# A change to a kernel

A Trainium2 kernel in Tile. Each change is traced through the code before it is run; then its result is given, and at the end why.

## The inputs

From the reference program:

~~~python
D_MODEL = 1024
BATCH = 1
SEQ = 1024
DEPTH = 1
CHUNK = 64
MIX_WIDTH = D_MODEL
ATTN_WIDTH = MIX_WIDTH // 2
N_HEADS = 8
HEAD_DIM = ATTN_WIDTH // N_HEADS
POOL_WIDTH = MIX_WIDTH - ATTN_WIDTH
POOL_WINDOWS = (2, 4, 8, 16)
N_POOL_GROUPS = len(POOL_WINDOWS)
POOL_GROUP = POOL_WIDTH // N_POOL_GROUPS
IN_WIDTH = 3 * ATTN_WIDTH + N_HEADS + POOL_WIDTH
D_FF = -(-(8 * D_MODEL) // (3 * 256)) * 256
Q_BLOCK = 128
EPS = 1e-6
kernel_name = "fox_pool_hybrid_block"
_drawn_inputs = setup_inputs
def setup_inputs(seed: int = 0) -> dict:
    key = jax.random.key(seed)
    ks = jax.random.split(key, 13)
    f32 = jnp.float32
    nrm = lambda k, shape, scale: jax.random.normal(k, shape, f32) * scale
    return {
        "x": jax.random.normal(ks[0], (BATCH, SEQ, D_MODEL), f32),
        "norm1_g": 1.0 + nrm(ks[1], (DEPTH, D_MODEL), 0.05),
        "w_in": nrm(ks[2], (DEPTH, D_MODEL, IN_WIDTH), D_MODEL ** -0.5),
        "b_forget": 2.0 + nrm(ks[3], (DEPTH, N_HEADS), 0.5),
        "w_pool": nrm(ks[4], (DEPTH, N_POOL_GROUPS, POOL_GROUP, POOL_GROUP), POOL_GROUP ** -0.5),
        "pool_scale": 1.0 + nrm(ks[5], (DEPTH, POOL_WIDTH), 0.1),
        "w_out": nrm(ks[6], (DEPTH, MIX_WIDTH, D_MODEL), MIX_WIDTH ** -0.5),
        "norm2_g": 1.0 + nrm(ks[7], (DEPTH, D_MODEL), 0.05),
        "w_gate": nrm(ks[8], (DEPTH, D_MODEL, D_FF), D_MODEL ** -0.5),
        "w_up": nrm(ks[9], (DEPTH, D_MODEL, D_FF), D_MODEL ** -0.5),
        "w_down": nrm(ks[10], (DEPTH, D_FF, D_MODEL), D_FF ** -0.5),
        "final_g": 1.0 + nrm(ks[11], (D_MODEL,), 0.05),
    }
def setup_inputs(seed=0):
    import zlib
    import numpy as np
    out = dict(_drawn_inputs(seed))
    spreads = {}
    factors = {}
    for name, (base, spread) in spreads.items():
        noise = np.random.default_rng([zlib.crc32(name.encode()), seed]).standard_normal(out[name].shape)
        drawn = base * np.exp(spread * noise) if base else spread * noise
        out[name] = __import__('jax').numpy.asarray(drawn.astype(out[name].dtype))
    for name, factor in factors.items():
        out[name] = (out[name] * factor).astype(out[name].dtype)
    return out
~~~

## The kernel

This version passes the check below. Parts that the changes do not touch are left out, as marked.

~~~python
from contextlib import ExitStack, contextmanager
import concourse.bass as bass
import concourse.tile as tile
from concourse import mybir
from concourse.masks import make_identity
from concourse._compat import with_exitstack
F32 = mybir.dt.float32
R = mybir.dt.float32r
AF = mybir.ActivationFunctionType
ALU = mybir.AluOpType
PSUM = bass.MemoryType.PSUM
DRAM = bass.MemoryType.DRAM
P = 128
S = 1024
D = 1024
NT = S // P
ND = D // P
H = 8
HD = 64
# ... lines 20 to 27 left out
NG = NF // 2
EPS = 1e-6
BIG = 1e38
# ... lines 31 to 53 left out
):
    nc = tc.nc
    xf, of = x[0], out[0]
# ... lines 57 to 64 left out
    dram = ctx.enter_context(tc.tile_pool(name="dram", bufs=1, space=DRAM))
    wpool = ctx.enter_context(pool("wpool", "right"))
# ... lines 67 to 74 left out
    def bank(name, tag, bufs, n=1):
        shape = [P, 512] if n == 1 else [P, n, 512]
        return ps_pool[1].tile(shape, F32, tag=tag, bufs=bufs, name=name)
# ... lines 78 to 83 left out
    nc.gpsimd.affine_select(
# ... lines 85 to 88 left out
        fill=BIG,
# ... lines 90 to 100 left out
    def split(hi, lo, src, eng=nc.vector):
        mark["hi"] = nc.scalar.activation(out=hi, in_=src, func=AF.Copy)
        return eng.tensor_tensor(out=lo, in0=src, in1=f32(hi), op=ALU.subtract)
# ... lines 104 to 111 left out
    def rms_rows(pl, src, gb, dst, name, spare=False, junk=None):
# ... lines 113 to 134 left out
    def mm3(ps, lh, ll, rh, rl, start, stop, read_open=False):
        kw = dict(skip_group_check=read_open)
        nc.tensor.matmul(ps, lh, rh, start=start, stop=False, **kw)
        nc.tensor.matmul(ps, lh, rl, start=False, stop=False, **kw)
        mark["mm"] = nc.tensor.matmul(ps, ll, rh, start=False, stop=stop, **kw)
    def wsplit(pl, src, name, tags=("wh", "wl"), nb=2, eng=nc.vector):
        wr = wpool.tile([P, 1024], F32, tag="wr", bufs=2, name=f"r_{name}")
# ... lines 142 to 151 left out
    def page_tiles(to, name):
        pl, tags, nb = to[0], to[1] if len(to) > 1 else ("wh", "wl"), to[2] if len(to) > 2 else 2
        if len(tags) == 1:
            both = pl.tile([P, 2, 1024], R, tag=tags[0], bufs=nb, name=f"hl_{name}")
            return both[:, 0, :], both[:, 1, :]
        return tuple(pl.tile([P, 1024], R, tag=t, bufs=nb, name=f"{x}_{name}") for x, t in zip("hl", tags))
# ... lines 158 to 168 left out
    def vsplit(ps, tt, p0):
        for k in range(2):
            src = ps[:, k * P : (k + 1) * P].rearrange("p (h e) -> p h e", e=HD)
# ... lines 172 to 176 left out
    with pool("early", "right") as ep:
# ... lines 178 to 204 left out
        for tt in range(2, NT):
# ... lines 206 to 250 left out
        def spread_norm(tt, rstd):
            for hs, spread in zip(HALVES, spreads):
                ins = nc.vector.scalar_tensor_tensor(
# ... lines 254 to 257 left out
        def row_rms(tt, before=()):
# ... lines 259 to 262 left out
        def first_rows():
# ... lines 264 to 269 left out
            with behind(mark["gcol"]):
                square = nc.vector.tensor_tensor_reduce(
                    out=junk[:, h1], in0=x0[:, h1], in1=x0[:, h1], scale=1.0 / D, scalar=EPS,
                    op0=ALU.mult, op1=ALU.add, accum_out=sums[1],
                )
            rstd = ep.tile([P, 1], F32, tag="rstd", bufs=4, name="rstd_a0")
            with behind(square):
                nc.vector.tensor_tensor(out=sums[0], in0=sums[0], in1=sums[1], op=ALU.add)
# ... lines 278 to 302 left out
        for tt in range(NT):
            xn = xts[tt]
            if tt > 1:
# ... lines 306 to 313 left out
                if tt == SPREAD_ROWS - 1:
                    for hs, spread in zip(HALVES, spreads):
                        nc.scalar.activation(out=gb[:, hs], in_=spread, func=AF.Copy)
            copies.append(transpose_split(xn, hTh, hTl, tt, f"a{tt}", ("t", 4)) if tt else None)
            ts = slice(tt * P, (tt + 1) * P)
            ps = bank(f"v01_{tt}", "s", 4)
            terms = [(c, k) for c in range(ND) for k in ("hh", "hl", "lh")] if tt else FIRST_ROW
            for n, (c, k) in enumerate(terms):
                nc.tensor.matmul(
                    ps[:, :VF], (hTl if k == "lh" else hTh)[:, c, ts], (wvl if k == "hl" else wvh)[:, c, :],
# ... lines 324 to 326 left out
            nc.vector.tensor_tensor(out=fl[:, tt, :], in0=ps[:, VW:VF], in1=bfb, op=ALU.add)
        with tc.issue_after(mark["rstd"].ins):
            nc.gpsimd.dma_start(out=pscale, in_=pool_scale[0].rearrange("(g p) -> p g", p=P))
        def ft(name):
            return ep.tile([P, NT, H], F32, name=name)
        fa, fe, fz, fz2, fs, fm = (ft(n) for n in ("fa", "fe", "fz", "fz2", "fs", "fm"))
# ... lines 333 to 335 left out
        nc.vector.tensor_scalar(out=fz2, in0=fe, scalar1=2.0, scalar2=None, op0=ALU.add)
# ... lines 337 to 339 left out
        nc.vector.tensor_scalar(
            out=fs, in0=fz2, scalar1=1.0 / 17, scalar2=1.0 / 15, op0=ALU.mult, op1=ALU.add
        )
        for n in range(13, 0, -2):
            nc.vector.tensor_tensor(out=fs, in0=fs, in1=fz2, op=ALU.mult)
            nc.vector.tensor_scalar(out=fs, in0=fs, scalar1=1.0 / n, scalar2=None, op0=ALU.add)
        nc.vector.tensor_tensor(out=fs, in0=fs, in1=fz, op=ALU.mult)
        nc.vector.tensor_scalar(out=fm, in0=fl, scalar1=0.0, scalar2=None, op0=ALU.min)
        nc.vector.scalar_tensor_tensor(
            out=fs, in0=fs, scalar=-2.0, in1=fm, op0=ALU.mult, op1=ALU.add
        )
        def decay():
            lfT = []
            for a in range(2):
                lfT.append(bank(f"lf{a}", "t", 4))
                for tt in range(4):
                    nc.tensor.transpose(lfT[a][0:H, tt * P : (tt + 1) * P], fs[:, 4 * a + tt, :], ident)
            def row(name, dt=F32):
                return ep.tile([P, S], dt, tag="x", bufs=4, name=name)[0:H, :]
# ... lines 359 to 363 left out
            for a in range(2):
                nc.vector.tensor_tensor_scan(
                    cc[:, a * 512 : (a + 1) * 512], lfT[a][0:H, :], zero,
                    0.0 if a == 0 else cc[:, 511:512], ALU.add, ALU.add,
                )
            split(chl[0], chl[1], cc)
            for n in range(2):
                chl.append(row(("nhi", "nlo")[n], R))
                nc.scalar.activation(out=chl[2 + n], in_=f32(chl[n]), func=AF.Copy, scale=-1.0)
            rows = [one, one, f32(chl[2]), f32(chl[3]), f32(chl[0]), f32(chl[1]), one, one]
            for n, row in enumerate(rows):
                (nc.sync if row is one else nc.gpsimd).dma_start(out=augd[:, n, :], in_=row)
        def mix(g):
            (ph, pl), (wph, wpl) = phl[g], wps[g]
            for tb in range(2):
                ts = slice(tb * 512, (tb + 1) * 512)
                ps = bank(f"m{g}_{tb}", *(("s", 4) if g > 1 else rotate("tp", 2)))
                mm3(ps, wph, wpl, ph[:, ts], pl[:, ts], True, True)
                if g > 1:
                    mo = e2(f"mo{g}_{tb}")[:, 0:512]
                else:
                    mo = ap_.tile([P, 512], F32, tag="th", bufs=4, name=f"mo{g}_{tb}")
                nc.scalar.activation(out=mo, in_=ps, func=AF.Copy, scale=pscale[:, g : g + 1])
                nc.sync.dma_start(out=mixd[NPAIR + g, :, ts], in_=mo)
        us, pfs, phl, wps = {}, {}, {}, {}
        def group_project(g, mid=None):
            with tc.issue_after(copies[NT - 1 if g < 3 else NT - 3].ins):
                wh, wl = wsplit(wpool, w_in_r[:, :, U0 + g * P : U0 + (g + 1) * P], f"u{g}", eng=nc.gpsimd)
# ... lines 392 to 396 left out
            with tc.issue_after(copies[NT - 1].ins):
                split(*wps[g], wpr, nc.gpsimd)
            u = us[g] = e2(f"u{g}")
            nc.vector.memset(u[:, 0:HALO], 0.0)
            for tb in range(2):
                ts = slice(tb * 512, (tb + 1) * 512)
                ps = bank(f"u{g}_{tb}", "s", 4)
                for c in range(ND):
                    mm3(ps, wh[:, c, :], wl[:, c, :], hTh[:, c, ts], hTl[:, c, ts], c == 0, c == ND - 1)
                nc.scalar.activation(out=u[:, HALO + tb * 512 : HALO + (tb + 1) * 512], in_=ps, func=AF.Copy)
                if mid and tb == 0:
                    mid()
        def group_pool(g, eng):
            u, w = us[g], WINDOWS[g]
            prev, d = u, 1
            while d < w:
# ... lines 413 to 415 left out
                eng.tensor_tensor(
                    out=nxt[:, HALO:], in0=prev[:, HALO:], in1=prev[:, HALO - d : HALO + S - d], op=ALU.add
# ... lines 418 to 420 left out
            nc.vector.scalar_tensor_tensor(
                out=pf[:, HALO:S], in0=prev[:, 2 * HALO :], scalar=1.0 / w, in1=u[:, 2 * HALO :],
# ... lines 423 to 434 left out
        def group_split(g, tiles):
            phl[g] = [t[:, 0:S] for t in tiles]
            split(*phl[g], pfs[g][:, 0:S])
        def early_split(g):
            group_split(g, [e2(f"ph{g}", R), e2(f"pl{g}", R)])
        pf01 = vpool.tile([P, 2, S], F32, tag="vc", bufs=1, name="pf01")
# ... lines 441 to 446 left out
        group_project(0, lambda: mix(3))
        group_pool(1, nc.vector)
        early_split(2)
        mix(2)
# ... lines 451 to 456 left out
    late_g = pool("attn", "right")
    ap_ = late_g.__enter__()
    stacks = {}
    def stack(name, j):
        return ap_.tile([P, S], R, tag=f"st{j}", bufs=6, name=name)
    def project(p, between=None):
        wqk = {}
        for kind in range(2):
            c0 = kind * AW + PAIR[p] * P
            wqk[kind] = [chunk(t, P) for t in wsplit(wpool, w_in_r[:, :, c0 : c0 + P], f"qk{kind}_{p}")]
        for kind in range(2):
# ... lines 468 to 471 left out
            if staged:
                lows = wpool.tile([P, 2, 512], R, tag="wr", bufs=2, name=f"lo{kind}_{p}")
# ... lines 474 to 481 left out
            for tb in range(2):
                ts = slice(tb * 512, (tb + 1) * 512)
                ps = bank(f"qk{kind}_{p}_{tb}", "m", 2)
                for c in range(ND):
                    mm3(ps, wh[:, c, :], wl[:, c, :], hTh[:, c, ts], hTl[:, c, ts], c == 0, c == ND - 1)
                    if c < ND - 1:
                        yield
                hi = ap_.tile([P, 512], R, tag="hi", bufs=2, name=f"hi{kind}_{p}_{tb}")
                nc.scalar.activation(out=hi, in_=ps, func=AF.Copy, scale=sc)
                if staged:
                    nc.vector.scalar_tensor_tensor(
                        out=lows[:, tb, :], in0=ps, scalar=sc, in1=f32(hi), op0=ALU.mult, op1=ALU.subtract
                    )
                for j in range(2):
                    js = slice(j * HD, (j + 1) * HD)
                    upper, lower = one[j][HD : 2 * HD, ts], two[j][0:HD, ts]
                    nc.sync.dma_start(out=f32(one[j][0:HD, ts]), in_=f32(hi[js, :]))
                    nc.sync.dma_start(out=f32((lower, upper)[kind]), in_=f32(hi[js, :]))
# ... lines 500 to 502 left out
                    else:
                        nc.vector.scalar_tensor_tensor(
                            out=low, in0=ps[js, :], scalar=sc, in1=f32(hi[js, :]), op0=ALU.mult, op1=ALU.subtract
                        )
                yield
    def project_v23():
# ... lines 509 to 511 left out
        for a in range(2):
            hl = wsplit(
                wpool, w_in_r[:, a * 4 : (a + 1) * 4, V_THEN : V_THEN + VW], f"v23_{a}"
            )
            wv.append([chunk(t, VW) for t in hl])
        for tt in range(NT):
            ts = slice(tt * P, (tt + 1) * P)
            ps = bank(f"v23_{tt}", "m", 2)
            for c in range(ND):
                wh, wl = wv[c // 4]
                mm3(
                    ps[:, :VW], hTh[:, c, ts], hTl[:, c, ts], wh[:, c % 4, :], wl[:, c % 4, :],
# ... lines 524 to 530 left out
    def scores(h, i):
# ... lines 532 to 535 left out
        ts = slice(i * P, (i + 1) * P)
        pr = ap_.tile([P, n], F32, tag=f"pr{i}", bufs=1, name=f"p{h}_{i}")
        mn = 3e38
        pieces = -(-n // 512)
        for n0 in range(0, n, n // pieces):
            n1 = n0 + n // pieces
            z = bank(f"z{h}_{i}_{n0}", *rotate("z", 3))[:, : n1 - n0]
            nc.tensor.matmul(z, q1[:, ts], k1[:, n0:n1], start=True, stop=False)
            nc.tensor.matmul(z, q2[0 : HD + AUG, ts], k2[0 : HD + AUG, n0:n1], start=False, stop=True)
            now = ap_.tile([P, 1], F32, tag="mn", bufs=8, name=f"mn{h}_{i}_{n0}")
            nc.vector.tensor_tensor_reduce(
                out=pr[:, n0:n1], in0=z, in1=wmask[:, S - n + n0 : S - n + n1], scale=1.0, scalar=mn,
                op0=ALU.add, op1=ALU.min, accum_out=now,
            )
            mn = now
        rs = ap_.tile([P, 1], F32, tag="rs", bufs=4, name=f"rs{h}_{i}")
        nc.scalar.activation(out=pr[:, :n], in_=pr[:, :n], func=AF.Exp, scale=-1.0, bias=mn, accum_out=rs)
        rr = ap_.tile([P, 1], F32, tag="rr", bufs=4, name=f"rr{h}_{i}")
# ... lines 554 to 558 left out
    def turn(h, sb, pc):
        spare = (h, sb) == (H - 1, NSB - 1) and pc > 1
        tp = bank(f"tp{h}_{sb}_{pc}", *(rotate("z", 3) if spare else rotate("tp", 2)))
# ... lines 562 to 569 left out
        th = ap_.tile([P, 512], R, tag="th", bufs=4, name=f"th{h}_{sb}_{pc}")
        tl = ap_.tile([P, 512], R, tag="tl", bufs=4, name=f"tl{h}_{sb}_{pc}")
        nc.scalar.activation(out=th[:, :w], in_=tp[:, :w], func=AF.Copy)
        nc.vector.tensor_tensor(out=tl[:, :w], in0=tp[:, :w], in1=f32(th[:, :w]), op=ALU.subtract)
        return spans, th, tl
    def values(h, sb, po, piece):
        p, j = divmod(h, 2)
        spans, th, tl = piece
        for s, o, first in spans:
            wd = (2 - first) * P
            for part in (th, tl):
                mark["pv"] = nc.tensor.matmul(
                    po[:, first * P : 2 * P], vt[p][:, s, j, :], part[:, o : o + wd],
                    start=(s == 0 and part is th), stop=(s == 2 * sb + 1 and part is tl),
                )
    def combine(h, sb, po):
# ... lines 586 to 588 left out
        at = ap_.tile([P, 256], F32, tag="at", bufs=2, name=f"at{h}_{sb}")
        nc.scalar.activation(out=at[mine, :], in_=po[other, 0:256], func=AF.Copy)
        nc.vector.tensor_tensor(out=at[mine, :], in0=po[mine, 0:256], in1=at[mine, :], op=ALU.add)
        nc.sync.dma_start(out=mixd[p, mine, sb * 256 : (sb + 1) * 256], in_=at[mine, :])
    NSB = NT // 2
    jobs = [(h, sb) for h in range(H) for sb in range(NSB)]
    AHEAD = {0: [], 1: [], 2: [], 3: []}
    def job_steps(n):
# ... lines 597 to 603 left out
        po = bank(f"po{h}_{sb}", "po", 1)
        steps = []
        held = []
        def tr(pc):
            held.append(turn(h, sb, pc))
        def pv(pc):
            values(h, sb, po, held[pc])
# ... lines 611 to 617 left out
        while t_steps or z_steps:
            if t_steps:
                steps.append(t_steps.pop(0))
            k = -(-len(z_steps) // max(1, len(t_steps)))
            for _ in range(k if t_steps else len(z_steps)):
                steps.append(z_steps.pop(0))
# ... lines 624 to 626 left out
    def attend(p, fill, counts, drain=True, events={}):
        if p == 0:
            for t in [(0, 0), (0, 1)]:
                begun.add(t)
                scores(*t)
        done = 0
        total = sum(counts)
        for n in range(2 * NSB):
            for do in events.get(n, []):
                do()
            steps = job_steps(2 * NSB * p + n)
            quota = counts[n]
            given = 0
            for k, step in enumerate(steps):
                for f in step:
                    f()
                want = quota * (k + 1) // len(steps)
                while given < want and next(fill, StopIteration) is not StopIteration:
                    given += 1
        if drain:
            for _ in fill:
                pass
    for n, _ in enumerate(project(0)):
        if n in (1, 9):
            g = 1 if n == 1 else 0
            group_split(g, [stack(f"ph{g}", 0), stack(f"pl{g}", 1)])
        if n in (7, 15):
            mix(1 if n == 7 else 0)
    def both(*gens):
        for g in gens:
            yield from g
    def page_source(kind, c):
        row = (PAIR[c] if c < NPAIR else c) * P
        return mixd[c] if kind == "mix" else w_out[0, row : row + P, :]
    sumd = {(kind, i): dram.tile([P, 4, 512], F32, name=f"sumd_{kind}{i}") for kind in ("mix", "wo") for i in range(2)}
    rounds = [("wo", 0), ("wo", 1), ("mix", 0), ("mix", 1)]
    quarters = {}
    def quarter_load(r):
        kind, i = rounds[r]
        t = quarters[r] = vpool.tile([P, 4, 512], F32, tag="vc", bufs=1, name=f"quarters{r}")
        for k in range(2):
            dst = t[:, 2 * k : 2 * k + 2, :].rearrange("p a e -> p (a e)")
            nc.sync.dma_start(out=dst, in_=page_source(kind, NPAIR + 2 * k + i))
    def quarter_sums(r):
        q0, q1, q2, q3 = (quarters[r][:, n, :] for n in range(4))
        def go(out, in0, in1, op=ALU.subtract):
            nc.gpsimd.tensor_tensor(out=out, in0=in0, in1=in1, op=op)
        if rounds[r][0] == "mix":
            go(q3, q1, q3, ALU.add)
            go(q1, q0, q1)
            go(q0, q3, q0)
            go(q2, q2, q0)
        else:
            go(q0, q1, q0)
            go(q1, q3, q1)
            go(q3, q3, q0)
            go(q2, q2, q3)
    def quarter_store(r):
        nc.sync.dma_start(out=sumd[rounds[r]], in_=quarters[r])
    def side(job):
        r, k = divmod(job, 3)
        return [lambda: (quarter_load, quarter_sums, quarter_store)[k](r)]
    attend(0, project(1), [5, 4, 4, 3, 8, 6, 6, 0], events={n: side(n) for n in range(8)})
    attend(
        1, both(project(2), project_v23()), [10, 7, 6, 8, 10, 8, 12, 0], events={n: side(8 + n) for n in range(4)}
    )
    W, VB, VC = (wpool,), (vpool, ("vb",), 1), (vpool, ("vc",), 1)
    ST0, ST1 = (ap_, ("st0", "st0"), 6), (ap_, ("st1", "st1"), 6)
    raw_pages, operands = {}, {}
    QUARTER = dict(
# ... lines 697 to 722 stand in the diff
    xw = ctx.enter_context(pool("xw"))
    XW = (("r1", 2), ("r0", 2), ("s1", 1), ("s2", 1), ("s3", 1), ("s4", 1))
    def xw_tile(tag, name, shape=None):
        return xw.tile(list(shape or (P, dict(XW)[tag], 1024)), F32, tag=tag, bufs=1, name=name)
    def xw_rows(order, name):
        rows, left = {}, list(order)
        for tag, n in XW:
            t = xw_tile(tag, f"{name}_{tag}")
            for k in range(n):
                rows[left.pop(0)] = t[:, k, :]
        return rows
    x2 = xw_rows([tt for a in range(NT // 2) for tt in (a, a + NT // 2)], "x2")
    junk2 = xw.tile([P, D], mybir.dt.bfloat16, name="junk2")
    x2d = [dram.tile([P, D], F32, name=f"x2d{tt}") for tt in range(NT)]
    def x2_load(tt):
        nc.sync.dma_start(out=x2[tt], in_=xf[tt * P : (tt + 1) * P, :])
    op_g = pool("outp")
    op = op_g.__enter__()
    row_banks = [("m", 2)]
    row_count = [0]
    def rows2(lhs, rhs, tt, name):
        ts = slice(tt * P, (tt + 1) * P)
        for hf in range(2):
            hs = slice(hf * 512, (hf + 1) * 512)
            ps = bank(f"{name}_{tt}_{hf}", *row_banks[row_count[0] % len(row_banks)])
            row_count[0] += 1
            for n, ((lh, ll), (rh, rl)) in enumerate(zip(lhs, rhs)):
                mm3(ps, lh[:, ts], ll[:, ts], rh[:, hs], rl[:, hs], n == 0, n == len(lhs) - 1)
# ... lines 751 to 844 stand in the diff
    def mix_halves(c):
        raw = vpool.tile([P, 2, 1024], F32, tag="va", bufs=1, name=f"r_mix{c}")[:, 0, :]
        hi, lo = page(("wr", "wr"), f"mix{c}")
        halves = [slice(a * 512, (a + 1) * 512) for a in range(2)]
        for hs in halves:
            nc.sync.dma_start(out=raw[:, hs], in_=mixd[c][:, hs])
        for hs in halves:
            split(hi[:, hs], lo[:, hs], raw[:, hs])
        return hi, lo
    last["lhs"].append(mix_halves(3))
    gb2 = wmask
    nc.sync.dma_start(out=gb2, in_=norm2_g[0].partition_broadcast(P))
    def last_row(tt):
        for hf, _ in enumerate(rows2(last["lhs"], last["rhs"], tt, "o2")):
            hs = slice(hf * 512, (hf + 1) * 512)
            mark["store", tt, hf] = nc.sync.dma_start(out=x2d[tt][:, hs], in_=x2[tt][:, hs])
    normed = {}
    def norm2(tt):
        return rms_rows(stat, x2[tt], gb2, x2[tt], f"b{tt}", junk=junk2)
    def norm2_aside(tt):
        ss = stat.tile([P, 1], F32, tag="ss", bufs=4, name=f"ss_b{tt}")
        nc.scalar.activation(out=junk2, in_=x2[tt], func=AF.Square, accum_out=ss)
        rstd = inv_rms(stat, ss, f"b{tt}")
        normed[tt] = [wk_tile("h", 10, f"nx{tt}_{a}") for a in range(2)]
        for a, t in enumerate(normed[tt]):
            hs = slice(a * 512, (a + 1) * 512)
            ins = nc.vector.scalar_tensor_tensor(
                out=t, in0=x2[tt][:, hs], scalar=rstd, in1=gb2[:, hs], op0=ALU.mult, op1=ALU.mult
            )
        return ins
    next(fill)
# ... lines 876 to 881 stand in the diff
    blk_g = pool("blk", "right")
    blk = blk_g.__enter__()
    KEYS = ("b11", "b21", "t2", "t3", "t1", "b22", "t4")
    IN_V = dict(b22h="va", t4h="vb", t4l="vc")
    def blk_tile(key, shape, dt, name):
        pl, tag = (vpool, IN_V[key]) if key in IN_V else (blk, key)
        return pl.tile(shape, dt, tag=tag, bufs=1, name=name)
    wgu = [w[0].rearrange("(c p) f -> p c f", p=P) for w in (w_gate, w_up)]
    BANKS = dict(zip([(c, n) for c in ("c1", "c2", "c3") for n in range(2)], ("z0", "z1", "z2", "tp0", "tp1", "po")))
    tbank = {}
    TURNS = dict(zip(ORDER, ("c3", "c2", "c1", "c3", "c1", "c2", "c3")))
    def turn2(tt):
        for a in range(2):
            at = (BANKS[TURNS[tt], a], 1) if tt != ORDER[-1] else ("m", 2)
            z = tbank[tt, a] = bank(f"tr{a}_b{tt}", *at)
            row = normed[tt][a] if tt in normed else x2[tt][:, a * 512 : (a + 1) * 512]
            for c in range(4):
                cs = slice(c * P, (c + 1) * P)
                mark["turn", tt] = nc.tensor.transpose(z[:, cs], row[:, cs], ident)
    def place(key, a, src, eng):
        ts = slice(a * P, (a + 1) * P)
        hi, lo = (t[:, :, ts] for t in blocks[key])
        return split(hi, lo, src.rearrange("p (c t) -> p c t", t=P), eng)
    def upper_blocks(a):
        place("b11", a, tbank[a, 0], nc.vector)
        place("b21", a, tbank[a, 1], nc.vector)
        for n in range(2):
            nc.scalar.activation(out=x2[a][:, n * 512 : (n + 1) * 512], in_=tbank[a, n], func=AF.Copy)
    def lower_steps(b):
        a = b - NT // 2
        b12, b22 = tbank[b, 0], tbank[b, 1]
        t1, t4 = x2[a][:, 0:512], x2[a][:, 512:D]
        t2, t3 = x2[b][:, 0:512], x2[b][:, 512:D]
        eng = nc.vector if b in ORDER[-2:] else nc.gpsimd
        def sub(out, in0, in1):
            return lambda: nc.vector.tensor_tensor(out=out, in0=in0, in1=in1, op=ALU.subtract)
        def copied():
            nc.scalar.activation(out=t3, in_=b12, func=AF.Copy)
            return sub(t3, b22, t3)()
        def block(key, src, eng):
            return lambda: place(key, a, src, eng)
        return dict(
            t1=sub(t1, b12, t1), t2=sub(t2, b22, t1), t3=copied, t4=sub(t4, t4, t2),
            T1=block("t1", t1, eng), T2=block("t2", t2, eng), T3=block("t3", t3, eng), T4=block("t4", t4, eng),
            B=block("b22", b22, nc.vector),
# ... lines 927 to 931 left out
    def turned_blocks(tt):
        (upper_blocks if tt < NT // 2 else lower_blocks)(tt)
    FIRST = ("P1", "P2", "P6", "P5", "P7", "P3", "P4")
    PRODUCTS = ("P1", "P2", "P6", "P7", "P5", "P3", "P4")
    BLOCK = dict(P1="b11", P2="b21", P6="t2", P7="t3", P5="t1", P3="b22", P4="t4")
    BANK = dict(P1="c1", P6="c1", P5="c1", P3="c1", P2="c2", P7="c3", P4="c3")
    FRESH = ("P1", "P2", "P7")
    CLOSING = ("P2", "P3", "P4")
    pages = {}
    count = [0]
    banks = {}
    def gu_page(name, src, raw=None):
        n = count[0]
        count[0] += 1
        hi, lo = page((("wh", "wl"), ("wh", "wl"), ("wr", "wr"))[n % 3], name)
        h2, l2 = (t.rearrange("p (g e) -> p g e", g=2) for t in (hi, lo))
        if raw:
            r = vpool.tile([P, 2, 1024], F32, tag=raw, bufs=1, name=f"r_{name}")[:, :, 0:512]
            for g in range(2):
                nc.sync.dma_start(out=r[:, g, :].rearrange("p (c e) -> p c e", e=P), in_=src[g])
            src = r
        if isinstance(src, list):
            for g in range(2):
                mark["page"] = split(h2[:, g, :], l2[:, g, :], src[g])
        else:
            mark["page"] = split(h2, l2, src, nc.gpsimd if raw else nc.vector)
        return hi, lo
    def product(j, k, n, cs=range(ND // 2)):
        if k in FRESH and 0 in cs:
            banks[BANK[k], n] = bank(f"gu{j}_{k}{n}", BANKS[BANK[k], n], 1)
        ps = banks[BANK[k], n]
        bh, bl = blocks[BLOCK[k]]
        wh, wl = pages[j, k]
        for c in cs:
            ws = slice(n * 512 + c * P, n * 512 + (c + 1) * P)
            mm3(
                ps, wh[:, ws], wl[:, ws], bh[:, c, :], bl[:, c, :],
                k in FRESH and c == 0, k in CLOSING and c == ND // 2 - 1, True,
            )
    src = [w[:, 0:4, 0:P] for w in wgu]
    pages[0, "P1"] = gu_page("gu0_P1", src, raw="vc")
    blocks = {k: [blk_tile(k + x, [P, ND // 2, 512], R, f"{k}{x}") for x in "hl"] for k in KEYS}
    raws = {}
    def gu_raw(j, f, halves=(0, 1)):
        if 0 in halves:
            raws[j, f] = xw_tile(f"r{f if j else 1 - f}", f"r{f}_{j}")
        f0 = (2 * j + f) * P
        cs = slice(halves[0] * 4, halves[-1] * 4 + 4)
        for n in range(2):
            dst = raws[j, f][:, n, :].rearrange("p (c e) -> p c e", e=P)
            nc.sync.dma_start(out=dst[:, cs, :], in_=wgu[n][:, cs, f0 : f0 + P])
    for n, tt in enumerate(ORDER):
        if n:
            last_row(tt)
            if n < NT - 1:
# ... lines 987 to 994 left out
    with tc.issue_after(mark["mm"].ins):
        product(0, "P1", 0)
    turn2(ORDER[-2])
    with tc.issue_after(mark["turn", ORDER[-2]].ins):
        product(0, "P1", 1)
# ... lines 1000 to 1004 left out
    def gu_parts(j):
        r0, r1 = raws[j, 0], raws[j, 1]
        return r0[:, :, 0:512], r0[:, :, 512:1024], r1[:, :, 0:512], r1[:, :, 512:1024]
    def gu_sums(j):
# ... lines 1009 to 1011 left out
        g(out=s1, in0=a21, in1=a22, op=ALU.add)
# ... lines 1013 to 1015 left out
        return dict(P1=a11, P2=a12, P6=s2, P7=s3, P5=s1, P3=s4, P4=a22)
    a11, a12, a21, a22 = gu_parts(0)
    s1, s2 = ([wk_tile("h", 10, f"s{i}_0{n}") for n in range(2)] for i in (1, 2))
    operands = {0: dict(P1=a11, P2=a12, P6=s2, P5=s1, P4=a22)}
    def first_page(k):
        pages[0, k] = gu_page(f"gu0_{k}", operands[0][k])
        return mark["page"]
    def sum1(n):
        return nc.vector.tensor_tensor(out=s1[n], in0=a21[:, n, :], in1=a22[:, n, :], op=ALU.add)
    def sum2(n):
        return nc.vector.tensor_tensor(out=s2[n], in0=s1[n], in1=a11[:, n, :], op=ALU.subtract)
    def sum3():
        s3 = operands[0]["P7"] = [wk_tile("h", 10, f"s3_0{n}") for n in range(2)]
        for n in range(2):
            ins = nc.vector.tensor_tensor(out=s3[n], in0=a11[:, n, :], in1=a21[:, n, :], op=ALU.subtract)
        return ins
    def sum4(n):
        s4 = operands[0].setdefault("P3", [])
# ... lines 1034 to 1037 left out
    def behind(do):
        def run():
            with tc.issue_after(mark["hi"].ins):
                return do()
        return run
    b6, b7 = ORDER[-2:]
    order = [
        lambda: first_page("P2"), step(b6, "t1"), step(b6, "t2"), lambda: norm2_aside(b7),
        lambda: sum1(0), lambda: sum1(1), step(b6, "T2"), lambda: sum2(0), lambda: sum2(1),
        lambda: turn2(b7), step(b7, "t1"), step(b7, "t2"), lambda: first_page("P6"), step(b7, "T2"),
        lambda: first_page("P5"), behind(step(b6, "T1")), behind(step(b7, "T1")),
        step(b6, "t3"), step(b6, "B"), step(b6, "T3"), step(b7, "t3"), step(b7, "B"), step(b7, "T3"),
        sum3, lambda: first_page("P7"), step(b6, "t4"), step(b7, "t4"), lambda: sum4(0), lambda: sum4(1),
        lambda: first_page("P3"), step(b6, "T4"), step(b7, "T4"),
        lambda: first_page("P4"),
    ]
    at = None
    for do in order:
        with tc.issue_after(at.ins) if at else ExitStack():
            ins = do()
        if ins is not None and ins.ins.engine == mybir.EngineType.DVE:
            at = ins
    snaps = {}
    def snap(j, key, n):
        tag = ("h", 10) if (j, key) == (0, "sU4") else ("su" if key == "sU2" else "sp", 2)
        t = snaps[j, key, n] = wk_tile(*tag, f"sn{j}_{key}{n}")
        nc.scalar.activation(out=t, in_=banks["c1", n], func=AF.Copy)
# ... lines 1065 to 1071 left out
    def corner(j, name, key, src, to):
        h = feature(j, name, to)
        q = wk_tile("q", 2, f"q{name}_{j}")
        if key is None:
            nc.scalar.activation(out=q, in_=banks[src, 0], func=AF.Silu)
            nc.vector.tensor_tensor(out=h, in0=banks[src, 1], in1=q, op=ALU.mult)
        else:
            nc.vector.tensor_tensor(out=q, in0=banks[src, 0], in1=snaps.pop((j, key, 0)), op=ALU.add)
            nc.scalar.activation(out=q, in_=q, func=AF.Silu)
            nc.vector.tensor_tensor(out=h, in0=banks[src, 1], in1=snaps.pop((j, key, 1)), op=ALU.add)
            nc.gpsimd.tensor_tensor(out=h, in0=h, in1=q, op=ALU.mult)
    def feature_sum(j, name, key, a, b, op):
        t = feature(j, name, key)
        eng = nc.gpsimd if j + 1 < NG else nc.vector
        eng.tensor_tensor(out=t, in0=feats[a], in1=feats[b], op=op)
    def spill(q=nc.scalar):
        while spills:
            d, h = spills.pop(0)
            q.dma_start(out=d, in_=h)
    def h22_from(j):
        return "P5" if j else "P7"
    def after(j, k):
        if k in ("P1", "P6", "P5"):
            for n in range(2):
                snap(j, dict(P1="sP1", P6="sU2", P5="sU4")[k], n)
        if k == ("P2" if j else "P5"):
            with tc.issue_after(at.ins) if j == 0 else ExitStack():
                corner(j, "h11", "sP1", "c2", "P1")
        if k == h22_from(j):
            corner(j, "h22", "sU4", "c3", "P4")
        if k == "P3":
            corner(j, "h12", None, "c1", None)
            feature_sum(j, "f1", "P5", "h12", "h22", ALU.add)
            feature_sum(j, "f2", "P6", "f1", "h11", ALU.subtract)
            feature_sum(j, "f3", "P7", "h11", "h12", ALU.subtract)
        if k == "P4":
            corner(j, "h21", "sU2", "c3", "P2")
            feature_sum(j, "f4", "P3", "h21", "f2", ALU.subtract)
    todo = [(j, k) for j in range(NG) for k in (PRODUCTS if j else FIRST)]
    for i, (j, k) in enumerate(todo):
        if i + 2 < len(todo):
            j2, k2 = todo[i + 2]
            if (j2, k2) not in pages:
                pages[j2, k2] = gu_page(f"gu{j2}_{k2}", operands[j2][k2])
            if k2 == "P3" and j2 + 1 < NG:
                gu_raw(j2 + 1, 0)
            if k2 == "P4" and j2 + 1 < NG:
                gu_raw(j2 + 1, 1)
                operands[j2 + 1] = gu_sums(j2 + 1)
# ... lines 1121 to 1130 left out
        after(j, k)
        pages.pop((j, k))
    gfb = wmask
    nc.sync.dma_start(out=gfb, in_=final_g.partition_broadcast(P))
    GROUPS = ((0, 1), (2, 3, 4), (5, 6, 7), (8, 9, 10))
    ORDER2 = ("P1", "P2", "P6", "P7", "P5", "P4", "P3")
# ... lines 1137 to 1139 left out
    SUMS = dict(P5="b21h", P6="b21l", P7="t2h", P4="t2l")
# ... lines 1141 to 1143 left out
    def down_raw(b, par):
# ... lines 1145 to 1149 left out
        for i, j in enumerate(g):
            f = 2 * j + par
            nc.sync.dma_start(out=t[:, i, :], in_=w_down[0, f * P : (f + 1) * P, :])
        moving[b, ("P1", "P2")[par]] = t[:, :, 0:512]
        moving[b, ("b12", "P3")[par]] = t[:, :, 512:D]
    def down_sum(b, k):
        a0, a1 = dict(P5=("b12", "P1"), P6=("P3", "P5"), P7=("P3", "b12"), P4=("P2", "P6"))[k]
        t = blk_tile(SUMS[k], [P, len(GROUPS[b]), 512], F32, f"sum{k}_{b}")
        eng = nc.gpsimd if b == 0 or (b, k) == (1, "P5") else nc.vector
        eng.tensor_tensor(out=t, in0=moving[b, a0], in1=moving[b, a1], op=ALU.subtract)
        moving[b, k] = t
    def down_load(i):
        b, k = steps2[i]
        n = len(GROUPS[b])
        if b == 0:
            r = wpool.tile([P, n, 512], F32, tag="wr", bufs=2, name=f"r_f{i}")
        else:
            r = blk_tile(("b11l", "b11h")[i % 2], [P, n, 512], F32, f"r_f{i}")
        for m, j in enumerate(GROUPS[b]):
            nc.sync.dma_start(out=r[:, m, :], in_=hsd[k, j])
        raw2[i] = r
    def down_page(i):
        b, k = steps2[i]
        n = len(GROUPS[b])
        fh, fl, wh, wl = (blk_tile(t, [P, n, 512], R, f"d{i}_{m}") for m, t in enumerate(PAGES[i % 2]))
        split(wh, wl, moving[b, k])
        split(fh, fl, raw2.pop(i))
# ... lines 1177 to 1182 left out
    for k in ("P5", "P6", "P7", "P4"):
        down_sum(0, k)
    x2 = xw_rows(range(NT), "x2f")
    for tt in range(NT):
# ... lines 1187 to 1194 left out
    def sides(tt):
        return halves if tt < NT // 2 else halves[::-1]
    LAST_ROW = NT // 2 - 1
    def final_early(tt):
        e = sides(tt)[0]
        part = early[tt] = late["p"].tile([P, 16], F32, name=f"sse{tt}")[:, 0:1]
        nc.scalar.activation(out=junk2[:, e], in_=x2[tt][:, e], func=AF.Square, accum_out=part)
        if tt == LAST_ROW:
            nc.gpsimd.tensor_scalar(out=part, in0=part, scalar1=1.0 / D, scalar2=EPS, op0=ALU.mult, op1=ALU.add)
        else:
            nc.gpsimd.tensor_scalar(out=part, in0=part, scalar1=D * EPS, scalar2=None, op0=ALU.add)
        nc.gpsimd.tensor_tensor(out=x2[tt][:, e], in0=x2[tt][:, e], in1=gfb[:, e], op=ALU.mult)
    def final_rms(tt):
# ... lines 1208 to 1211 left out
        nc.gpsimd.tensor_scalar(
            out=ms, in0=ss, scalar1=early[tt], scalar2=1.0 / D, op0=ALU.add, op1=ALU.mult
# ... lines 1214 to 1216 left out
    def final(tt):
# ... lines 1218 to 1224 left out
        with tc.issue_after(mark["sq"].ins):
            nc.scalar.activation(out=row[:, e], in_=row[:, e], func=AF.Copy, scale=rstd)
        (nc.scalar if tt == NT // 2 - 1 else nc.sync).dma_start(out=rows[:, e], in_=row[:, e])
    def last_block(ps, g, ts, operands):
        fh, fl, wh, wl = operands
        tt = LAST_ROW
# ... lines 1231 to 1233 left out
        total = early[tt]
        nc.vector.tensor_tensor(out=row[:, mids[1]], in0=ps[:, 256:512], in1=row[:, mids[1]], op=ALU.add)
        banks2 = [ps[:, 0:256], bank("dlast", *BANK3[-1])[:, 0:256]]
        for a in range(2):
            cs = slice(a * 256, (a + 1) * 256)
            for m in range(len(g)):
                mm3(
                    banks2[a], fh[:, m, ts], fl[:, m, ts], wh[:, m, cs], wl[:, m, cs],
                    a == 1 and m == 0, m == len(g) - 1, True,
                )
            at = nc.vector.tensor_tensor(out=row[:, mids[a]], in0=banks2[a], in1=row[:, mids[a]], op=ALU.add)
# ... lines 1245 to 1247 left out
            if a == 0:
                nc.gpsimd.tensor_tensor(out=total, in0=total, in1=sums[0], op=ALU.add)
        return at, sums[1], total
    ADDS = dict(P1=(0, 0), P2=(0, 0), P6=(1, 0), P7=(1, 1), P5=(1, 1), P4=(1, 0), P3=(0, 1))
    finished = []
    held = {}
    for i, (b, k) in enumerate(steps2):
        g = GROUPS[b]
        last_group = b == len(GROUPS) - 1
        more = b + 1 < len(GROUPS)
        if b and k in ("P1", "P2", "P6"):
            with tc.issue_after(added.ins):
                down_sum(b, dict(P1="P6", P2="P7", P6="P4")[k])
# ... lines 1261 to 1264 left out
        if k == "P6" and more:
            down_raw(b + 1, 0)
        if k == "P4" and more:
            down_sum(b + 1, "P5")
            down_raw(b + 1, 1)
        fh, fl, wh, wl = stationary.pop(i)
        for c in range(NT // 2):
            ts = slice(c * P, (c + 1) * P)
            kind = 1 if k in ("P1", "P6", "P5", "P3") else 3
            if k in ("P1", "P2", "P7"):
                held[kind, c] = bank(f"d{i}_{c}", *((BANK1[c], 1) if kind == 1 else BANK3[c]))
            ps = held[kind, c]
            if last_group and k == "P3" and c == LAST_ROW:
                added, ss, total = last_block(ps, g, ts, (fh, fl, wh, wl))
                final(finished[-1])
                with tc.issue_after(added.ins):
                    nc.vector.tensor_tensor(out=ss, in0=ss, in1=total, op=ALU.add)
# ... lines 1282 to 1285 left out
            for m in range(len(g)):
                mm3(
                    ps, fh[:, m, ts], fl[:, m, ts], wh[:, m, :], wl[:, m, :],
                    k in ("P1", "P2", "P7") and m == 0, k in ("P2", "P4", "P3") and m == len(g) - 1, True,
                )
            down, right = ADDS[k]
            row = x2[c + down * NT // 2][:, halves[right]]
            added = nc.vector.tensor_tensor(out=row, in0=ps, in1=row, op=ALU.add)
            if last_group and k in ("P6", "P5"):
                final_early(c + right * NT // 2)
            if last_group and k in ("P4", "P3"):
                tt = c + down * NT // 2
# ... lines 1298 to 1311 left out
def kernel(**inputs):
# ... lines 1313 to 1318 left out
    arrays, args = {}, []
    for name in _INS:
        a = _np.ascontiguousarray(inputs[name])
        arrays[f"in_{name}_dram"] = a
        args.append(
            nc.dram_tensor(f"in_{name}_dram", a.shape, _mybir.dt.from_np(a.dtype), kind="ExternalInput").ap()
        )
    for i, (shape, dtype) in enumerate(_OUTS):
        dt = _mybir.dt.from_np(_np.dtype(dtype))
        args.append(nc.dram_tensor(f"out_{i}_dram", shape, dt, kind="ExternalOutput").ap())
# ... lines 1329 to 1332 left out
~~~

## The check

Each version is built for the chip and then run in the instruction-level simulator with its race detector on. The run must end, and the outputs must be finite and agree with the reference within bounds. A version can fail by a data race, a semaphore race, a deadlock, NaN or inf, wrong values, a read of memory that it has not written, or a refusal by the build. The simulator fills memory that was never written with NaN and refuses most reads of bytes that still belong to an earlier tile. Tile gives a tile its slot at its first write; tiles of one tag take their slots in the order in which the code first writes them, while other ready work may be reordered; a deadlock over slots is found when the kernel is built.

## Change 1, to the kernel above

~~~diff
--- before.py
+++ after.py
@@ -697,26 +697,37 @@
         mix=dict(P1=(0, 0), P2=(1, 0), P4=(1, 1), P6=0, P7=1, P3=2, P5=3),
         wo=dict(P1=(0, 0), P2=(1, 0), P3=(1, 1), P5=0, P7=1, P4=2, P6=3),
     )
+    LATE = (("wo", 2), ("mix", 2), ("wo", 3))
     def raw_page(kind, c):
-        t = raw_pages[kind, c] = wpool.tile([P, 1024], F32, tag="wr", bufs=2, name=f"r_{kind}{c}")
-        if not isinstance(c, str):
-            nc.sync.dma_start(out=t, in_=page_source(kind, c))
+        if (kind, c) in LATE:
+            ts = [ap_.tile([P, 512], F32, tag="hi", bufs=2, name=f"r_{kind}{c}_{i}") for i in range(2)]
+        else:
+            whole = wpool.tile([P, 1024], F32, tag="wr", bufs=2, name=f"r_{kind}{c}")
+            ts = [whole[:, i * 512 : (i + 1) * 512] for i in range(2)]
+        raw_pages[kind, c] = ts if (kind, c) in LATE else [whole]
+        if not isinstance(c, str) and (kind, c) not in LATE:
+            nc.sync.dma_start(out=whole, in_=page_source(kind, c))
             return
-        at = QUARTER[kind][c]
-        for i in range(2):
-            if isinstance(at, int):
-                src = sumd[kind, i][:, at, :]
+        for i, t in enumerate(ts):
+            if not isinstance(c, str):
+                src = page_source(kind, c)[:, i * 512 : (i + 1) * 512]
+            elif isinstance(QUARTER[kind][c], int):
+                src = sumd[kind, i][:, QUARTER[kind][c], :]
             else:
+                at = QUARTER[kind][c]
                 src = page_source(kind, NPAIR + 2 * at[0] + i)[:, at[1] * 512 : (at[1] + 1) * 512]
-            nc.sync.dma_start(out=t[:, i * 512 : (i + 1) * 512], in_=src)
+            nc.sync.dma_start(out=t, in_=src)
     def split_page(kind, c, to, eng):
-        pages = operands[kind, c] = page_tiles(to, f"{kind}{c}")
-        split(*pages, raw_pages.pop((kind, c)), eng)
+        hi, lo = operands[kind, c] = page_tiles(to, f"{kind}{c}")
+        raws = raw_pages.pop((kind, c))
+        n = 1024 // len(raws)
+        for i, raw in enumerate(raws):
+            split(hi[:, i * n : (i + 1) * n], lo[:, i * n : (i + 1) * n], raw, eng)
     def first_chunk():
         for kind, to in (("mix", VB), ("wo", W)):
-            raw_page(kind, "P6")
-            split_page(kind, "P6", to, nc.gpsimd)
-        raw_page("mix", "P7")
+            raw_page(kind, 0)
+            split_page(kind, 0, to, nc.gpsimd)
+        raw_page("mix", "P2")
     attend(2, project(3, first_chunk), [5, 2, 1, 6, 14, 7, 7, 1])
     hpool_g.__exit__(None, None, None)
     ORDER = (0, 4, 1, 5, 2, 3, 6, 7)
@@ -751,94 +762,86 @@
             nc.vector.tensor_tensor(out=x2[tt][:, hs], in0=ps, in1=x2[tt][:, hs], op=ALU.add)
             yield
     M, O = (op, ("mh", "ml")), (op, ("oh", "ol"))
-    total = [ap_.tile([P, S], F32, tag="st0", bufs=6, name=f"total{n}") for n in range(2)]
-    def total_of(c):
-        return total[c // 2][:, c % 2 * 512 : (c % 2 + 1) * 512]
     def x2_half(tt, hf):
         return x2[tt][:, hf * 512 : (hf + 1) * 512]
-    def add_to(out, ps):
+    def half_load(tt, hf):
+        nc.sync.dma_start(out=x2_half(tt, hf), in_=xf[tt * P : (tt + 1) * P, hf * 512 : (hf + 1) * 512])
+    def add_to(tt, hf, ps):
+        out = x2_half(tt, hf)
         nc.vector.tensor_tensor(out=out, in0=ps, in1=out, op=ALU.add)
-    def add_total(c, *places):
-        for tt, hf in places:
-            out = x2_half(tt, hf)
-            nc.gpsimd.tensor_tensor(out=out, in0=out, in1=total_of(c), op=ALU.add)
     def part(ps, k, c, start, stop):
         (ah, al), (bh, bl) = operands["mix", k], operands["wo", k]
         for i in range(2):
             ts, hs = slice(i * 512 + c * P, i * 512 + (c + 1) * P), slice(i * 512, (i + 1) * 512)
             mm3(ps, ah[:, ts], al[:, ts], bh[:, hs], bl[:, hs], start and i == 0, stop and i == 1, True)
-    def whole(ps, tt, hf, start):
+    def whole(ps, tt, hf, start, stop):
         (ah, al), (bh, bl) = operands["mix", 0], operands["wo", 0]
         ts, hs = slice(tt * P, (tt + 1) * P), slice(hf * 512, (hf + 1) * 512)
-        mm3(ps, ah[:, ts], al[:, ts], bh[:, hs], bl[:, hs], start, True, True)
+        mm3(ps, ah[:, ts], al[:, ts], bh[:, hs], bl[:, hs], start, stop, True)
     NH = NT // 2
+    V, G = nc.vector, nc.gpsimd
     SPLITS = [
-        ("mix", "P7", M, nc.vector, -1), ("wo", "P7", O, nc.vector, 0),
-        ("mix", "P4", M, nc.vector, 2), ("wo", "P4", O, nc.vector, 3),
-        ("mix", "P1", VB, nc.gpsimd, 4), ("wo", "P1", W, nc.gpsimd, 5), ("wo", "P2", W, nc.gpsimd, 6),
-        ("mix", 0, VC, nc.gpsimd, 7), ("wo", 0, ST1, nc.vector, 8), ("mix", "P2", O, nc.vector, 11),
-        ("mix", "P5", M, nc.gpsimd, 12), ("wo", "P5", O, nc.gpsimd, 13), ("wo", 1, M, nc.gpsimd, 14),
-        ("mix", "P3", VB, nc.vector, 19), ("wo", "P3", W, nc.vector, 20), ("wo", 3, W, nc.gpsimd, 21),
-        ("mix", 1, O, nc.gpsimd, 22), ("mix", 2, M, nc.gpsimd, 25), ("wo", 2, O, nc.gpsimd, 26),
+        ("mix", "P2", M, G, -1), ("wo", "P2", O, V, 0), ("mix", "P7", M, G, 2), ("wo", "P7", O, V, 3),
+        ("mix", "P4", ST1, G, 5), ("wo", "P4", VC, V, 6), ("mix", "P1", M, G, 8), ("wo", "P1", O, V, 9),
+        ("mix", "P6", M, G, 12), ("wo", "P6", O, G, 13), ("mix", "P5", ST0, G, 14), ("wo", "P5", W, V, 15),
+        ("mix", "P3", ST1, G, 16), ("wo", "P3", VC, G, 18), ("wo", 1, O, V, 24), ("mix", 1, M, G, 24),
+        ("wo", 2, O, V, 26), ("mix", 2, M, G, 27), ("wo", 3, W, V, 30),
     ]
+    FIRST_LATE = len(SPLITS) - len(LATE)
+    HALF_LOADS = {
+        0: [(0, 0), (1, 0)], 1: [(2, 0), (3, 0)], 5: [(4, 0), (5, 0)], 7: [(6, 0), (7, 0)],
+        12: [(0, 1), (1, 1)], 16: [(2, 1), (3, 1)],
+    }
     def ahead_of(s):
         for n, (kind, c, to, eng, at) in enumerate(SPLITS):
             if at == s:
                 split_page(kind, c, to, eng)
-                if n + 2 < len(SPLITS):
-                    raw_page(*SPLITS[n + 2][:2])
+                after = n + 1 if (kind, c) in LATE else n + 2
+                if after < len(SPLITS) and (SPLITS[after][:2] not in LATE or (kind, c) in LATE or after == FIRST_LATE):
+                    raw_page(*SPLITS[after][:2])
+        for tt, hf in HALF_LOADS.get(s, []):
+            half_load(tt, hf)
     def output_steps():
         held = {}
         def fresh(k, c):
             held[c] = bank(f"{k}_{c}", "m", 2)
             return held[c]
-        def p6(c):
-            ps = fresh("o6", c)
-            part(ps, "P6", c, True, True)
-            nc.scalar.activation(out=total_of(c), in_=ps, func=AF.Copy)
-        def p7(c):
-            part(fresh("o7", c), "P7", c, True, False)
-            add_to(x2_half(NH + c, 1), held[c])
-        def p4(c):
-            part(held[c], "P4", c, False, True)
-            add_to(x2_half(NH + c, 0), held[c])
-        def p1(c):
-            part(fresh("o1", c), "P1", c, True, False)
-            add_to(total_of(c), held[c])
-            add_total(c, (NH + c, 0))
-        def p2(c):
-            part(held[c], "P2", c, False, False)
-            whole(held[c], c, 0, False)
-            add_to(x2_half(c, 0), held[c])
-        def p5(c):
-            part(fresh("o5", c), "P5", c, True, True)
-            add_to(total_of(c), held[c])
-            add_total(c, (c, 1), (NH + c, 1))
-        def p3(c):
-            part(fresh("o3", c), "P3", c, True, False)
-            whole(held[c], c, 1, False)
-            add_to(x2_half(c, 1), held[c])
-        def rest(c):
-            for hf in range(2):
-                ps = bank(f"o0_{c}_{hf}", "m", 2)
-                whole(ps, NH + c, hf, True)
-                add_to(x2_half(NH + c, hf), ps)
-        def pairs(*fs):
-            return [(f, 2 * n + c) for n in range(2) for f in fs for c in range(2)]
-        order = [(p6, c) for c in range(NH)] + pairs(p7, p4) + pairs(p1, p2)
-        order += [(f, c) for f in (p5, p3, rest) for c in range(NH)]
+        def alone(c):
+            for tt in (NH + 2 * c, NH + 2 * c + 1):
+                ps = fresh("o0", tt)
+                whole(ps, tt, 1, True, True)
+                add_to(tt, 1, ps)
+        def link(k, down, right, start, stop, more=False):
+            def do(c):
+                ps = fresh(f"o{k}", c) if start else held[c]
+                part(ps, k, c, start, stop and not more)
+                tt = c + down * NH
+                if more:
+                    whole(ps, tt, right, False, stop)
+                add_to(tt, right, ps)
+            return do
+        def chain(*links):
+            return [(link(*args), 2 * n + c) for n in range(2) for args in links for c in range(2)]
+        order = [(alone, 0), (alone, 1)]
+        order += chain(("P2", 0, 0, True, True, True))
+        order += chain(("P7", 1, 1, True, False), ("P4", 1, 0, False, True, True))
+        order += chain(
+            ("P1", 0, 0, True, False), ("P6", 1, 0, False, False), ("P5", 1, 1, False, False),
+            ("P3", 0, 1, False, True, True),
+        )
         for s, (f, c) in enumerate(order):
             ahead_of(s)
             f(c)
             yield
+        ahead_of(len(order))
     raw_page(*SPLITS[1][:2])
+    for tt in range(NH, NT):
+        half_load(tt, 1)
     ahead_of(-1)
-    for tt in (*range(NH, NT), *range(NH)):
-        x2_load(tt)
     fill = output_steps()
-    attend(3, fill, [3, 3, 4, 4, 4, 4, 3, 2], drain=False)
+    attend(3, fill, [2, 3, 4, 3, 4, 4, 3, 2], drain=False)
     last = {
-        k: [operands[kind, c] for c in (1, 2, 3) if (kind, c) in operands] for k, kind in (("lhs", "mix"), ("rhs", "wo"))
+        k: [operands[kind, 1]] for k, kind in (("lhs", "mix"), ("rhs", "wo"))
     }
     def page(tag, name):
         return [wpool.tile([P, 1024], R, tag=t, bufs=2, name=f"{name}_{x}") for t, x in zip(tag, "hl")]
@@ -876,6 +879,8 @@
     with tc.issue_after(mark["pv"].ins):
         for _ in fill:
             pass
+    last["rhs"] += [operands["wo", 2], operands["wo", 3]]
+    last["lhs"].insert(1, operands["mix", 2])
     last_row(ORDER[0])
     norm2(ORDER[0])
     late_g.__exit__(None, None, None)
~~~

### Trace

1. Hunks in order.
 - Hunk 1: adds `LATE`. `raw_page` gives the late pages two [P,512] F32 tiles of `ap_` tag "hi" (bufs 2) and keeps "wr" for the rest. `split_page` loops over a list of raws. `first_chunk` takes page 0 of mix (VB) and wo (W), then loads raw mix P2.
 - Hunk 2: removes the `total` tiles (tag "st0") and `add_total`; adds `half_load`; `add_to` takes (tt, hf); `whole` gains `stop`; new `SPLITS`, `FIRST_LATE` and `HALF_LOADS`. `output_steps` becomes chains in "m" banks. The quotas of `attend(3, ...)` change, and `last` starts with page 1 only.
 - Hunk 3: adds wo 2, wo 3 and mix 2 to `last` once `fill` is drained.

2. Hunk 1, `first_chunk`. Is `mixd[0]` complete when read? `raw_page("mix", 0)` reads `page_source` = `mixd[0]`, stored by `combine` for heads 0 and 1. The call sits in `attend(2, project(3, first_chunk), ...)`, after the jobs of heads 0 to 3. The tag traffic is still three "wr" raws, one "vb" page and one wh/wl page, as with P6. Raw mix P2 takes `QUARTER` (1,0), that is `mixd[6]` and `mixd[7]`, stored by `mix(2)` and `mix(3)` long before. Closed.

3. Step numbers. `order` has 2 `alone` (s0-1), P2 s2-5, then for each n the pairs P7, P4: P7 s6-7, P4 s8-9, P7 s10-11, P4 s12-13. Then P1 s14-15, P6 s16-17, P5 s18-19, P3 s20-21, and again P1 s22-23, P6 s24-25, P5 s26-27, P3 s28-29. That is 30 yields, with `ahead_of(30)` after the loop.

4. Is every operand split before its use? P2 at -1 and 0, used s2. P7 at 2 and 3, used s6. P4 at 5 and 6, used s8. P1 at 8 and 9, used s14. P6 at 12 and 13, used s16. P5 at 14 and 15, used s18. P3 at 16 and 18, used s20. Page 0 precedes all of them. Closed.

5. Raw schedule. Entry n frees its raw and loads n+2. First trip: raw 0 (mix P2) comes from `first_chunk`, raw 1 from `raw_page(*SPLITS[1][:2])`; `ahead_of(-1)` splits 0 and loads 2. Middle: n=8 at s12 loads 10. At the end, n=12 (s16) loads wo 1 and n=13 (s18) loads mix 1.
 n=14 (wo 1, s24) has `after` = 16 = `FIRST_LATE` (19-3), so wo 2 is loaded. n=15 has `after` = 17, in `LATE`, not 16, and mix 1 is not late: skipped. n=16 (late) loads 17, n=17 loads 18, n=18 reaches 19 and stops. Each raw is loaded once and popped once.

6. Could the two "hi" slots block? Wo 2 takes both after s24; the earlier holders are the `hi` tiles of `project(3)`, drained in `attend(2)`. Mix 2 follows the split of wo 2 at s26, wo 3 follows the split of mix 2 at s27. Every release is earlier in the code. The size [P,512] at 4 bytes equals the R tiles of that tag.

7. Could "wr" deadlock with `mix_halves(3)`, which takes both slots as `page(("wr", "wr"), ...)` and holds them to the last row? The last raws in "wr" are wo 1 and mix 1, both split at s24. The quotas 2+3+4+3+4+4+3+2 = 25 run s0 to s24 inside `attend(3)`, because `want` reaches `quota` on each job's last step. So both slots are released by code ahead of `mix_halves`, and the late raws after it never ask for "wr". Closed.

8. Does `operands["mix", 1]` exist when `last` is built? It is set in `ahead_of(24)`, run by the 25th `next`. The margin is zero but it holds; wo 1 is set there too.

9. M slots (bufs 2): P2, P7, P1 at s8 (P2 ended s5), P6 at s12 (P7 ended s11), mix 1 at s24 (P1 ended s23), mix 2 at s27 (P6 ended s25). O slots: P2, P7, P1 at s9, P6 at s13, wo 1 at s24, wo 2 at s26 after P6's s25. Each reuse follows the last reader. At the end M holds mix 1 and mix 2, O holds wo 1 and wo 2, for the last rows.

10. Other slots. W: wo 0 lives to s29, wo P5 joins at s15, and wo 3 comes at s30, when wo 0 and P5 (ended s27) are both done; the later `gu0_P1` page takes the other slot. VC: wo P4 at s6 ends s13; wo P3 comes at s18; `raw="vc"` comes after s29. VB holds mix 0 to s29.
 ST1: the six slots hold four pair-3 stacks and two more; mix P4 takes those two at s5, in job 2 of `attend(3)`, when head 5's scores are finished. Mix P3 at s16 needs two again: P4 ended at s13. ST0: mix P5 takes the two slots that `total` had. No tag grows.

11. PSUM "m", bufs 2. `alone` uses four tiles one after another, each read by `add_to` before its slot returns. In the long chain `held[c]` of two columns fills both banks from P1 to P3. Does anything ask for a third in between? After `attend(3)` the code up to the drain has `mix_halves` and definitions only; the next `rows2` call is `last_row(ORDER[0])`, after the drain. No stall.

12. Accumulate flags. The Trainium skill's PSUM page says that a matmul with `first_mm` clears the bits of its whole bank in the quadrants written, and later ones without it add where the bit is set. P1 starts with `start and i == 0`; P6, P5, P3 and `whole` pass False, on the same 512 columns. One group per bank at a time, so no clear hits another group.
 The mid-chain reads by VectorE meet TensorE writes on that bank; the PSUM page calls unsynchronised access a collision. These are the same tile `ps`, so Tile tracks the read and the next write and orders them. The matmuls pass `True` as `read_open`, so the open-group check is skipped.

13. Algebra. Old: (1,0) = P7+P4+P1+P6+whole; (1,1) = P7+P1+P6+P5+whole; (0,0) = P1+P2+whole; (0,1) = P1+P6+P5+P3+whole. New: `alone` gives whole for rows 4-7 at half 1; P2 plus whole goes to (0,0); P7 to (1,1); P7+P4+whole to (1,0). Then P1 to (0,0), P1+P6 to (1,0), P1+P6+P5 to (1,1), and with P3 and whole to (0,1). All four agree, each whole once.

14. x2 halves. Half 1 of rows 4-7 is loaded before s0. (0..3,0) load at s0-1, first added s2-5. (4,0),(5,0) load at s5, added s8-9; (6,0),(7,0) at s7, added s12-13. (0,1),(1,1) load at s12, added s20-21; (2,1),(3,1) at s16, added s28-29. All 16 halves are loaded once, ahead of their add. No NaN source here.

15. Tail. `next(fill)` runs s25; the drain runs s26-29 and, on the final resume, `ahead_of(30)`, so wo 3 exists before `last["rhs"] += ...`. Left operands: [mix 1, mix 3] with insert(1, mix 2) gives 1,2,3; right gives 1,2,3. The zip pairs them. `late_g.__exit__` follows, when the "hi" raws are split. The later `operands = {0: ...}` rebinds after the last `part`. The local `after` in `ahead_of` hides the later function only inside it.

16. Engine legality. GpSimd splits read raw SBUF and write SBUF; PSUM is read only by VectorE in `add_to`. Half-page splits slice `hi` and `lo` at 512 columns, a form `mix_halves` uses too.

17. Weighing. No fault was found. The riskiest access is the use of both "wr" slots by mix 3 while three pages are still to load; it closes on the `LATE` branch with `tag="hi"` and on 25 quota steps that reach the splits at s24. The forecast is a pass, with residual risk in the unprinted parts of `project` and of the pools.

Verdict before the run: it passes the check (chance of passing: 89 in 100).

### Result

The version passed the check.

## Why change 1 passed

A near version deadlocked:

~~~text
DeadlockException: Deadlock detected!
Tile r1_0_4782 (needed by I-4783, InstDMACopy from kernel.py::973) is waiting for a slot of tag 'r0' of pool 'xw' (bufs=1); all of that tag's slots are held by x2_r0_3529.
Tile r_wo3_4401 (needed by I-4402, InstDMACopy from kernel.py::703) is waiting for a slot of tag 'wr' of pool 'wpool' (bufs=2); all of that tag's slots are held by mix3_h_4381, mix3_l_4382.
Tile o2_4_0_4495 (needed by I-4496, InstMatmult from kernel.py::137) is waiting for a slot of tag 'm' of pool 'ps_attn' (bufs=2); all of that tag's slots are held by o2_0_0_4445, o2_0_1_4454.
[cut]
~~~

From that version to this one:

~~~diff
--- before.py
+++ after.py
@@ -698,19 +698,30 @@
         wo=dict(P1=(0, 0), P2=(1, 0), P3=(1, 1), P5=0, P7=1, P4=2, P6=3),
     )
+    LATE = (("wo", 2), ("mix", 2), ("wo", 3))
     def raw_page(kind, c):
-        t = raw_pages[kind, c] = wpool.tile([P, 1024], F32, tag="wr", bufs=2, name=f"r_{kind}{c}")
-        if not isinstance(c, str):
-            nc.sync.dma_start(out=t, in_=page_source(kind, c))
+        if (kind, c) in LATE:
+            ts = [ap_.tile([P, 512], F32, tag="hi", bufs=2, name=f"r_{kind}{c}_{i}") for i in range(2)]
+        else:
+            whole = wpool.tile([P, 1024], F32, tag="wr", bufs=2, name=f"r_{kind}{c}")
+            ts = [whole[:, i * 512 : (i + 1) * 512] for i in range(2)]
+        raw_pages[kind, c] = ts if (kind, c) in LATE else [whole]
+        if not isinstance(c, str) and (kind, c) not in LATE:
+            nc.sync.dma_start(out=whole, in_=page_source(kind, c))
             return
-        at = QUARTER[kind][c]
-        for i in range(2):
-            if isinstance(at, int):
-                src = sumd[kind, i][:, at, :]
+        for i, t in enumerate(ts):
+            if not isinstance(c, str):
+                src = page_source(kind, c)[:, i * 512 : (i + 1) * 512]
+            elif isinstance(QUARTER[kind][c], int):
+                src = sumd[kind, i][:, QUARTER[kind][c], :]
             else:
+                at = QUARTER[kind][c]
                 src = page_source(kind, NPAIR + 2 * at[0] + i)[:, at[1] * 512 : (at[1] + 1) * 512]
-            nc.sync.dma_start(out=t[:, i * 512 : (i + 1) * 512], in_=src)
+            nc.sync.dma_start(out=t, in_=src)
     def split_page(kind, c, to, eng):
-        pages = operands[kind, c] = page_tiles(to, f"{kind}{c}")
-        split(*pages, raw_pages.pop((kind, c)), eng)
+        hi, lo = operands[kind, c] = page_tiles(to, f"{kind}{c}")
+        raws = raw_pages.pop((kind, c))
+        n = 1024 // len(raws)
+        for i, raw in enumerate(raws):
+            split(hi[:, i * n : (i + 1) * n], lo[:, i * n : (i + 1) * n], raw, eng)
     def first_chunk():
         for kind, to in (("mix", VB), ("wo", W)):
@@ -777,4 +788,5 @@
         ("wo", 2, O, V, 26), ("mix", 2, M, G, 27), ("wo", 3, W, V, 30),
     ]
+    FIRST_LATE = len(SPLITS) - len(LATE)
     HALF_LOADS = {
         0: [(0, 0), (1, 0)], 1: [(2, 0), (3, 0)], 5: [(4, 0), (5, 0)], 7: [(6, 0), (7, 0)],
@@ -785,6 +797,7 @@
             if at == s:
                 split_page(kind, c, to, eng)
-                if n + 2 < len(SPLITS):
-                    raw_page(*SPLITS[n + 2][:2])
+                after = n + 1 if (kind, c) in LATE else n + 2
+                if after < len(SPLITS) and (SPLITS[after][:2] not in LATE or (kind, c) in LATE or after == FIRST_LATE):
+                    raw_page(*SPLITS[after][:2])
         for tt, hf in HALF_LOADS.get(s, []):
             half_load(tt, hf)
@@ -829,5 +842,5 @@
     attend(3, fill, [2, 3, 4, 3, 4, 4, 3, 2], drain=False)
     last = {
-        k: [operands[kind, c] for c in (1, 2) if (kind, c) in operands] for k, kind in (("lhs", "mix"), ("rhs", "wo"))
+        k: [operands[kind, 1]] for k, kind in (("lhs", "mix"), ("rhs", "wo"))
     }
     def page(tag, name):
@@ -867,5 +880,6 @@
         for _ in fill:
             pass
-    last["rhs"].insert(2, operands["wo", 3])
+    last["rhs"] += [operands["wo", 2], operands["wo", 3]]
+    last["lhs"].insert(1, operands["mix", 2])
     last_row(ORDER[0])
     norm2(ORDER[0])
~~~

The tightest place is the two "wr" slots. `mix_halves(3)` takes both through `page(("wr", "wr"), ...)`, and the tiles `hi` and `lo` stay until the last rows have read them. Any raw page first written to "wr" after that must wait for those rows.

The near version did this. Its `ahead_of(26)`, once it had split wo 2, ran `raw_page(*SPLITS[n + 2][:2])`, so wo 3 asked for "wr". The message gives the holders: `r_wo3_4401` waits while "all of that tag's slots are held by mix3_h_4381, mix3_l_4382". Those are released only after the last rows, and the rows need wo 3 through `last["rhs"].insert(2, operands["wo", 3])`. `o2_4_0_4495`, waiting for an "m" bank held by `o2_0_0` and `o2_0_1`, shows the rows stalled; the wait of `r1_0` on `x2_r0` is likely the same jam further on.

The passing version puts the three `LATE` pages in `tag="hi"`, and the `after` test loads mix 2 only once wo 2 is split and wo 3 only once mix 2 is split, so one page at a time fills the two "hi" slots. The quotas sum to 25, so steps 0 to 24 run in `attend(3, ...)` and the last "wr" raws, wo 1 and mix 1, are split at step 24, before `mix_halves(3)`. The deciding rule, that tiles of one tag get slots in code order of first write, is Tile's, and the message bears it out.

On a chip. No chip run of this version is shown, and a pass in the simulator leaves that open.

The trace in hindsight. The forecast was right. Step 7 decided it, with step 5 for the load order and step 6 for the "hi" slots; recounting gives 19 entries, `FIRST_LATE` 16, 30 steps and 25 quota steps. Step 11 is false in "has mix_halves and definitions only": before the drain there are also the `gb2` load and `next(fill)`, though step 25 there uses an already held bank. Step 17's "while three pages are still to load" is false too: the raw of wo 2 is loaded at step 24, before `mix_halves(3)`, so three pages are still to be split but only mix 2 and wo 3 are still to be loaded. Step 10's "four pair-3 stacks" and "head 5's scores are finished" rest on left-out lines, as does step 2's timing of `first_chunk`. The pass settles that these slots do not jam and that page 2 is counted. The trace did not meet a second difference: by the printed lines the near version would drop page 2, since neither operand exists when `last` is built (not run); the passing version adds both after the drain.

To carry over. When a change moves page loads later, find every tile that later code takes from the same tag and holds until those pages are used. Check that the last load into that tag is split before that tile's first write, or give the late pages another tag.
